# A change to a kernel

A Trainium2 kernel in raw Bass. Each change is traced through the code before it is run; then its result is given, and at the end why.

## The inputs

From the reference program:

~~~python
D_MODEL = 1024
BATCH = 1
SEQ = 512
DEPTH = 1
D_MIX = D_MODEL
D_A = D_MIX // 2
D_B = D_MIX - D_A
HEAD_A = 64
G_A = D_A // HEAD_A
HEAD_B = 64
H_B = D_B // HEAD_B
CHUNK = 128
DECAY_RANK = 64
ICLR_RANK = 64
LN_EPS = 1e-5
GN_EPS = 64e-5
ALPHA = (2 * DEPTH) ** 0.25
BETA = (8 * DEPTH) ** -0.25
N_COLS_A = 3 * D_A
N_COLS_B = 4 * D_B + DECAY_RANK + ICLR_RANK
N_COLS = N_COLS_A + N_COLS_B
DEPTH_2 = 2
CTX_LEN = 256
GRID_W = 64
N_MIXERS = 3
E_BRANCH = 2 * D_MODEL
MLA_HEADS = D_MODEL // 64
MLA_NOPE = 128
MLA_ROPE = 64
MLA_V = 128
MLA_WIDTH = MLA_HEADS * MLA_V
MLA_Q_RANK = D_MODEL // 4
MLA_KV_RANK = D_MODEL // 8
MLA_SPLITS = (MLA_Q_RANK, MLA_Q_RANK + MLA_KV_RANK, MLA_Q_RANK + MLA_KV_RANK + MLA_ROPE)
MLA_IN = MLA_Q_RANK + MLA_KV_RANK + MLA_ROPE + MLA_WIDTH
ROPE_BASE = 10000.0
Q_BLOCK = 128
S5_GROUP = 16
S5_GROUPS = E_BRANCH // S5_GROUP
S5_STATE = 64
S5_CHUNK = 128
DT_MIN = 0.001
DT_MAX = 0.1
CONV_WIDTH = 31
CONV_PAD = CONV_WIDTH // 2
def setup_inputs(seed=0):
    out = dict(first_inputs(seed))
    for name, value in second_inputs(seed + 1).items():
        if name != "x":
            out[name + "_2"] = value
    return out
def setup_inputs(seed=0):
    import zlib
    import numpy as np
    out = dict(_drawn_inputs(seed))
    spreads = {}
    factors = {'b_ada': 3.985,
     'ln_v_g': 8.0,
     'ln_v_b': 8.0,
     'b_spatial': 3.405,
     'w_up': 3.04,
     'k_k': 5.125,
     'k_a': 3.3,
     'gn_g': 7.695,
     'gn_b': 8.0,
     'ln_b': 2.761,
     'c_2': 2.767,
     'ctx_2': 8.0,
     'c_ctx_2': 8.0,
     'b_mod_2': 8.0,
     'mla_w_in_2': 2.946,
     'mla_q_norm_2': 8.0,
     'mla_kv_norm_2': 8.0,
     'mla_w_uq_2': 8.0,
     'mla_w_uk_2': 8.0,
     'mla_w_uv_2': 3.115,
     'mla_w_out_2': 3.155,
     's5_w_in_2': 4.412,
     's5_lam_re_2': 64.0,
     's5_lam_im_2': 64.0,
     's5_log_dt_2': 64.0,
     's5_b_re_2': 64.0,
     's5_b_im_2': 64.0,
     's5_c_re_2': 64.0,
     's5_c_im_2': 64.0,
     's5_d_2': 4.871,
     's5_w_glu_2': 4.421,
     's5_b_glu_2': 51.104,
     's5_w_out_2': 4.358}
    for name, (base, spread) in spreads.items():
        noise = np.random.default_rng([zlib.crc32(name.encode()), seed]).standard_normal(out[name].shape)
        drawn = base * np.exp(spread * noise) if base else spread * noise
        out[name] = __import__('jax').numpy.asarray(drawn.astype(out[name].dtype))
    for name, factor in factors.items():
        out[name] = (out[name] * factor).astype(out[name].dtype)
    return out
~~~

## The kernel

This version passes the check below. Parts that the changes do not touch are left out, as marked.

~~~python
import math
from contextlib import ExitStack
import numpy as np
import concourse.bass as bass
from concourse import mybir
ALU = mybir.AluOpType
ACT = mybir.ActivationFunctionType
AX = mybir.AxisListType
F32 = mybir.dt.float32
F32R = mybir.dt.float32r
P = 128
BANK = 512
D = 1024
KD = D // P
T = 512
CTX = 256
# ... lines 17 to 20 left out
HEAD = 64
NPAIR = D_B // P
CHUNK = 64
NCHUNK = T // CHUNK
W_IN_TILES = 29
IN_ORDER = [*range(4, 8), *range(0, 4), *range(8, W_IN_TILES)]
LEVELS = 5
# ... lines 28 to 34 left out
SOFTMAX_SCALE = (128 + 64) ** -0.5
GROUPS, STATE, GS = 128, 64, 16
PAIRS = GROUPS // 2
STEP = 8
C_LAT, C_CTX = T // STEP, CTX // STEP
C_ALL = C_CTX + C_LAT
SLOT = KD * P
RING = 6
# ... lines 43 to 49 stand in the diff
    ("c_2", KD), ("c_ctx_2", KD), ("b_mod_0", 3 * KD), ("b_mod_1", 3 * KD), ("ln_g_20", KD),
    ("ln_b_20", KD), ("ln_g_21", KD), ("ln_b_21", KD), ("q_norm", 2), ("kv_norm", 1),
# ... lines 52 to 57 left out
def constants():
    r = np.arange(P)
    row, col = r[:, None], r[None, :]
# ... lines 61 to 77 left out
    out["reset"] = np.tile((np.arange(T) % CHUNK != 0).astype(np.float32), (P, 1))
    pos = np.arange(T, dtype=np.float32)
    inv = (np.float32(10000.0) ** (-np.arange(16, dtype=np.float32) / np.float32(16))).astype(np.float32)
    ang_r = np.floor(pos / 64)[:, None] * inv
    ang_c = (pos % 64)[:, None] * inv
# ... lines 83 to 96 stand in the diff
    s += [("mla_in", i, SLOT, ("mla_in", i)) for i in range(4)]
    s += [("mla_in", i, SLOT, ("mla_in", i)) for i in range(4, 20)]
    s += [("mla_head", i, 768, ("head", i)) for i in range(HEADS)]
    s += [("mla_out", i, SLOT, ("mla_out", i)) for i in range(2 * KD)]
# ... lines 101 to 104 left out
class Count:
    def __init__(self, semaphore, table):
        self.semaphore, self.table, self.value = semaphore, table, 0
    def mark(self, *step):
        self.table[step] = (self.semaphore, self.value)
    def up(self, *step):
        self.value += 1
        if step:
            self.mark(*step)
        return self.value
def build(nc, io, known):
    stream = weight_stream()
    slot_of = {key: n for n, (_, _, _, key) in enumerate(stream)}
    memory = ExitStack()
    with memory:
        psum = memory.enter_context(nc.psum_tensor("psum", [P, 8, BANK], F32))
        pe_done = memory.enter_context(nc.semaphore("pe_done"))
        act_done = memory.enter_context(nc.semaphore("act_done"))
        dve_done = memory.enter_context(nc.semaphore("dve_done"))
        pool_done = memory.enter_context(nc.semaphore("pool_done"))
        done = {"pe": pe_done, "act": act_done, "dve": dve_done, "pool": pool_done}
        steps = {}
        pe_count, act_count = Count("pe", steps), Count("act", steps)
        dve_count, pool_count = Count("dve", steps), Count("pool", steps)
        def at(*step):
            who, count = known.get(step, ("pe", 1))
            return done[who], count
        small_loaded = memory.enter_context(nc.semaphore("small_loaded"))
        x_loaded = memory.enter_context(nc.semaphore("x_loaded"))
# ... lines 134 to 136 left out
        slot_loaded = [memory.enter_context(nc.semaphore(f"slot_loaded_{i}")) for i in range(RING)]
        s5_loaded = [memory.enter_context(nc.semaphore(f"s5_loaded_{i}")) for i in range(4)]
        lam_loaded = memory.enter_context(nc.semaphore("lam_loaded"))
        table_loaded = memory.enter_context(nc.semaphore("table_loaded"))
        lags_moved = [memory.enter_context(nc.semaphore(f"lags_moved_{i}")) for i in range(4)]
        def sb(stack, name, shape):
            return stack.enter_context(nc.sbuf_tensor(name, [P] + shape, F32))
        ring = sb(memory, "ring", [RING, SLOT])
        const = sb(memory, "const", [CONST_ROOM])
# ... lines 146 to 156 stand in the diff
                return const[:, n:n + CHUNK]
            n = MASKS.index(name)
# ... lines 159 to 164 stand in the diff
        def slot(key):
            return ring[:, slot_of[key] % RING, :]
        def tile_w(key, k, width=P):
            return slot(key)[:, k * width:(k + 1) * width]
        def need_slot(e, key):
            n = slot_of[key]
            e.wait_ge(slot_loaded[n % RING], 16 * (n // RING + 1))
        def bank(n, a=0, b=BANK):
            return psum[:, n, a:b]
        def flat(a, b):
            return psum[:, :, :].rearrange("p b n -> p (b n)")[:, a:b]
        def over(ap, n):
# ... lines 177 to 208 stand in the diff
                parts = [(flat(5 * BANK - CTX, 5 * BANK), 0, CTX), (flat(5 * BANK, 5 * BANK + T), CTX, T)]
            sums = flat(5 * BANK + T - tokens, 5 * BANK + T)
# ... lines 211 to 215 left out
                            ins = nc.tensor.matmul(o, mask("ones"), src[:, k, a:a + n],
                                                   start=(k == 0), stop=(k == KD - 1))
# ... lines 218 to 255 left out
        def split_weights(name, buffers, keys):
# ... lines 257 to 279 left out
            def pe_part(pe, u, out, values, first, last):
                pe.wait_ge(*at(name, "rest", u))
                for k in range(UNIT_K):
                    ks = slice(k * P, (k + 1) * P)
# ... lines 284 to 300 left out
        def start_dve(dve):
            for i, v in enumerate((LN_EPS, GN_EPS, NORM_EPS, 1e-12)):
                nc.vector.memset(eps[:, i:i + 1], v).then_inc(dve_done, 1)
# ... lines 304 to 351 stand in the diff
        uT = sb(gm, "uT", [4, T])
        gT = sb(gm, "gT", [4, T])
# ... lines 354 to 397 left out
        def project_dve(dve):
# ... lines 399 to 402 left out
            for i in range(17):
# ... lines 404 to 407 left out
                dst = rkvg[:, i, :] if i < 16 else wdad[:, :]
# ... lines 409 to 512 left out
        up = sb(rw, "up", [D_B])
# ... lines 514 to 537 left out
        def half(e):
            return slice(64 * e, 64 * e + 64)
# ... lines 540 to 545 left out
        def rwkv_start_dve(dve):
            nc.vector.tensor_scalar(kscale[:, 0, :], col("k_a"), -1.0, 1.0, ALU.mult, ALU.add).then_inc(dve_done, 1)
# ... lines 548 to 551 left out
        def rwkv_prep_pe(pe, q):
            if q == 0:
                pe.wait_ge(*at("tanh_wd"))
# ... lines 555 to 580 stand in the diff
                ins.then_inc(pe_done, 1)
                pe_count.up("rw", q, "turned", tt)
        def rwkv_prep_act(act, q):
# ... lines 584 to 586 left out
            nc.scalar.activation(a_cm[:, :], bank(0), ACT.Sigmoid, bias=col("w0", q)).then_inc(act_done, 1)
# ... lines 588 to 608 left out
        def rwkv_prep_dve(dve, q):
# ... lines 610 to 624 left out
            dve.wait_ge(dve_done, dve_count.up("rw", q, "G"))
            v.tensor_scalar(k_new[:, :], k_, col("k_k", q), None, ALU.mult).then_inc(dve_done, 1)
# ... lines 627 to 632 stand in the diff
            v.tensor_tensor(kk[:, :], k_new[:, :], tmp[:, :], ALU.mult).then_inc(dve_done, 1)
            dve.wait_ge(dve_done, dve_count.up())
            dve.wait_ge(*at("rw", q, "rate"))
            v.tensor_scalar(k_new[:, :], b_rate[:, :], col("k_a", q), kscale[:, 0, q:q + 1], ALU.mult, ALU.add).then_inc(dve_done, 1)
# ... lines 637 to 654 left out
            v.tensor_tensor(ke_cm[:, :], k_new[:, :], ke_cm[:, :], ALU.mult).then_inc(dve_done, 1)
# ... lines 656 to 662 stand in the diff
        def rwkv_unit_pe(pe, q):
# ... lines 664 to 692 left out
            for level in range(1, LEVELS + 1):
                last = level == LEVELS
# ... lines 695 to 713 left out
            for e in range(2):
                b = 4 * e + 1
                ZT, AKV = unit["ZT", e], unit["AKV", e]
                pe.wait_ge(*at("rw", q, "AKV_copied", e))
                pe.wait_ge(*at("rw", q, ("ZT", LEVELS), e))
                for tt in range(TT):
                    for part in range(2):
                        for odd in range(2):
                            h = half(odd)
                            src = tm[h, tt, 0, half(e)] if part == 0 else AKV[h, tt, :]
# ... lines 724 to 727 left out
            for e in range(2):
# ... lines 729 to 747 left out
                for tt in range(TT):
                    for odd in range(2):
                        rows = half(odd)
                        o = psum[half(e), 4 * odd, tt * HEAD:(tt + 1) * HEAD]
                        mm(o, W[rows, tt, 0:HEAD], tm[rows, tt, 1, half(e)], start=True, stop=True)
                    for part in range(2):
                        for odd in range(2):
                            rows = half(odd)
                            o = psum[half(e), 4 * odd, 256 + tt * HEAD:256 + (tt + 1) * HEAD]
                            lhs, rhs = ((tm[rows, tt, 1, half(e)], W[rows, tt, HEAD:P]),
                                        (tm[rows, tt, 2, half(e)], tm[rows, tt, 3, half(e)]))[part]
                            ins = mm(o, lhs, rhs, start=(part == 0), stop=(part == 1))
# ... lines 760 to 766 stand in the diff
                pe.wait_ge(*at("rw", q, "state_added", c))
                for e in range(2):
                    ins = mm(psum[half(e), 3 + 4 * odd, tt * CHUNK:(tt + 1) * CHUNK], states[half(e), c, :], r_read[half(e), cs],
# ... lines 770 to 773 left out
                if c < NCHUNK - 1:
                    for e in range(2):
                        ins = mm(psum[half(e), 5, c * HEAD:(c + 1) * HEAD], carry[half(e), c, :], states[half(e), c, :],
# ... lines 777 to 784 stand in the diff
                nc.scalar.activation(unit["AT", e][:, :, :], blocks(4 * e + 1), ACT.Copy).then_inc(act_done, 1)
                act.wait_ge(act_done, act_count.up("rw", q, "AT_copied", e))
            for level in range(1, LEVELS + 1):
                for e in range(2):
                    act.wait_ge(*at("rw", q, ("U", level), e))
                    nc.scalar.activation(unit["U", e][:, :, :], blocks(4 * e + 1), ACT.Copy).then_inc(act_done, 1)
                    act.wait_ge(act_done, act_count.up("rw", q, ("U_copied", level), e))
            for e in range(2):
                act.wait_ge(*at("rw", q, "AKV", e))
                nc.scalar.activation(unit["AKV", e][:, :, :], tt4(bank(4 * e, 0, 256)), ACT.Copy).then_inc(act_done, 1)
                act.wait_ge(act_done, act_count.up("rw", q, "AKV_copied", e))
            for e in range(2):
# ... lines 797 to 802 stand in the diff
                act.wait_ge(act_done, act_count.up("rw", q, "y_copied"))
# ... lines 804 to 814 left out
        def rwkv_unit_dve(dve, q):
# ... lines 816 to 863 left out
            for odd in range(2):
                v.tensor_tensor(carry[:, odd:NCHUNK:2, :], blocks(4 * odd), decay_eye[:, odd:NCHUNK:2, :],
                                ALU.add).then_inc(dve_done, 1)
                dve.wait_ge(dve_done, dve_count.up("rw", q, "carry"))
            for odd in range(2):
                v.tensor_copy(inject[:, odd:NCHUNK:2, :], tt4(bank(4 * odd, 256, 512))).then_inc(dve_done, 1)
# ... lines 870 to 872 left out
            for c in range(1, NCHUNK - 1):
                dve.wait_ge(*at("rw", q, "state_mm", c))
# ... lines 875 to 881 stand in the diff
                nc.tensor.matmul(bank(2 * (q % 2)), mask("block_ones"), rkvg[:, q, :], start=True, stop=True).then_inc(pe_done, 1)
                pe_count.up("gn", q, "sum")
                pe.wait_ge(*at("gn", q, "sq"))
                nc.tensor.matmul(bank(2 * (q % 2) + 1), mask("block_ones"), tmp[:, :], start=True, stop=True).then_inc(pe_done, 1)
                pe_count.up("gn", q, "ss")
        def group_norm_act(act):
            for q in range(NPAIR):
                act.wait_ge(*at("gn", q, "ss"))
                nc.scalar.activation(kk[:, :], bank(2 * (q % 2) + 1), ACT.Sqrt, bias=eps[:, 1:2], scale=1.0 / HEAD).then_inc(act_done, 1)
# ... lines 891 to 964 left out
        NPD = 2 * PAIRS
        power = sb(layers, "power", [2, NPD, STEP + 1])
        b_factor = sb(layers, "b_factor", [2, NPD])
        decay8 = sb(layers, "decay8", [NPD])
# ... lines 969 to 1016 left out
                        ins = nc.tensor.matmul(o, mask("ones"), sq3[:, 0, a:a + n], start=True, stop=True)
# ... lines 1018 to 1024 left out
                            ins = nc.tensor.matmul(o, mask("ones"), (sq3[:, 1, a:a + n], h2q[:, a:a + n])[i],
                                                   start=(i == 0), stop=(i == 1))
# ... lines 1027 to 1061 left out
            def tt(o, a, b, op):
                v.tensor_tensor(o, a, b, op).then_inc(dve_done, 1)
                dve.wait_ge(dve_done, dve_count.up())
# ... lines 1065 to 1442 left out
        s5 = ExitStack()
        TILE_PAIRS = PAIRS // KE
        TPD = 2 * TILE_PAIRS
        bc = sb(s5, "bc", [4, TPD, GS])
        b_bar = sb(s5, "b_bar", [2, 2, TPD, GS])
        b_bar_split = sb(s5, "b_bar_split", [2, TPD, 2, GS])
        c_pow = sb(s5, "c_pow", [2, 2, TPD, STEP + 1, GS])
# ... lines 1450 to 1457 stand in the diff
        skip = sb(s5, "skip", [PAIRS])
        eye = sb(s5, "eye", [GS])
        u_tm = ctxT[:, :, :].rearrange("p k t -> p (k t)").rearrange("p (b g s i) -> p b g s i", b=2, s=STEP, i=GS)
        b_bar = const[:, CONST_ROOM - 2 * TPD * GS:CONST_ROOM].rearrange("p (r t i) -> p r t i", r=2, i=GS)
        lags = const[:, 4 * P:4 * P + 2 * 4 * 240].rearrange("p (b g n) -> p b g n", b=2, n=240)
        mod_c, mod_s, zs = (dve_tmp[:, i * 4 * C_ALL:(i + 1) * 4 * C_ALL].rearrange("p (d r c) -> p d r c", d=2, r=2)
                            for i in range(3))
        def s5_start_dve(dve):
            v = nc.vector
            for k in range(KD):
                v.tensor_scalar(h3[:, k, :, 0:C_CTX], ctxT[:, k, :].rearrange("p (c s) -> p s c", s=STEP),
                                mods[1][:, KD + k, 0:1], mods[1][:, k, 0:1], ALU.mult, ALU.add).then_inc(dve_done, 1)
                dve.wait_ge(dve_done, dve_count.up())
# ... lines 1471 to 1476 stand in the diff
            dve.wait_ge(dve_done, dve_count.up())
        def tile_cols(m):
            return slice(m * TPD, (m + 1) * TPD)
        def b_bar_pool(pool, m):
            def tt(o, a, b, op, *key):
                nc.gpsimd.tensor_tensor(o, a, b, op).then_inc(pool_done, 1)
                pool.wait_ge(pool_done, pool_count.up(*key))
# ... lines 1484 to 1494 left out
        def b_pow_pool(pool, m):
            def tt(o, a, b, op, *key):
                nc.gpsimd.tensor_tensor(o, a, b, op).then_inc(pool_done, 1)
                pool.wait_ge(pool_done, pool_count.up(*key))
# ... lines 1499 to 1501 left out
            part = pool_tmp[:, :].rearrange("p (t s i) -> p t s i", t=TILE_PAIRS, s=STEP)
# ... lines 1503 to 1513 left out
        def c_pow_dve(dve, m, i):
# ... lines 1515 to 1522 left out
            part = dve_tmp[:, :].rearrange("p (t s i) -> p t s i", t=TPD, s=n)
# ... lines 1524 to 1580 left out
        def u_act(act, m, hf):
# ... lines 1582 to 1586 left out
            src = psum[0:C_ALL, hf, :].rearrange("p (s g i) -> p g s i", s=4, i=GS)
# ... lines 1588 to 1590 left out
        def b_split_act(act, m):
# ... lines 1592 to 1596 left out
            for e in range(2):
                nc.scalar.activation(b_bar_split[:, :, :, e, :], b_bar, ACT.Copy,
                                     scale=mask("block_ones")[:, 64 * e:64 * e + 1]).then_inc(act_done, 1)
# ... lines 1600 to 1617 left out
        def lags_dve(dve, m):
            if m >= KE:
                return
            rows = slice(0, 2 * GS)
            for hf in range(2):
# ... lines 1623 to 1625 left out
                src = psum[rows, 4, :].rearrange("p (g n) -> p g n", g=2)[:, :, 0:240]
# ... lines 1627 to 1637 left out
        def turn_pe(pe, n):
            m, pair = divmod(n, TILE_PAIRS)
# ... lines 1640 to 1656 left out
            for e in range(2):
                src = u_tm[0:C_ALL, m % 2, 2 * pair + e, :, :].rearrange("p s i -> p (s i)")
# ... lines 1659 to 1661 left out
        def turn_act(act, n):
            if n >= PAIRS:
                return
            act.wait_ge(*at("s5", "b_turned", n))
# ... lines 1666 to 1682 stand in the diff
            pe.wait_ge(*at("s5", "u_t", n))
            if n >= 1:
                pe.wait_ge(*at("s5", "x_read", n - 1))
            for d in range(2):
                for ri in range(2):
# ... lines 1688 to 1694 stand in the diff
            v = nc.vector
            m, pair = divmod(n, TILE_PAIRS)
            def tt(o, a, b, op, *key):
                v.tensor_tensor(o, a, b, op).then_inc(dve_done, 1)
                dve.wait_ge(dve_done, dve_count.up(*key))
            x = bank(6, 0, 4 * C_ALL).rearrange("p (d r c) -> p d r c", d=2, r=2)
# ... lines 1701 to 1725 stand in the diff
            if n >= 1:
                pe.wait_ge(*at("s5", "y_tm", n - 1))
# ... lines 1728 to 1739 stand in the diff
        def y_act(act, n):
            m, pair = divmod(n, TILE_PAIRS)
# ... lines 1742 to 1744 left out
            for e in range(2):
                g = 2 * pair + e
                nc.scalar.activation(y_tm[0:C_LAT, :, g * GS:(g + 1) * GS],
                                     psum[0:C_LAT, 5 + 2 * e, 0:P].rearrange("p (t i) -> p t i", i=GS), ACT.Copy).then_inc(act_done, 1)
# ... lines 1749 to 1783 left out
        def s5_act(act):
            u_act(act, 0, 0)
# ... lines 1786 to 1795 stand in the diff
                        u_act(act, m + 1, 0)
                    if pair == 2:
# ... lines 1798 to 1942 left out
        def output_sync(sp):
            for k in range(KD):
                sp.wait_ge(*at("ln3", "out", k))
                sp.dma_start(io["out"][:, k, :], z3[:, k, :]).then_inc(stored, 16)
            sp.wait_ge(stored, 16 * KD)
# ... lines 1948 to 1963 stand in the diff
                        sp.dma_start(up[64 * e2:64 * e2 + 64, :], io["up"][64 * e2:64 * e2 + 64, :]).then_inc(gmlp_loaded, 16)
                if n == slot_of[("mla_in", 4)]:
                    sp.wait_ge(*at("end", "first_block", "dve"))
                    sp.wait_ge(*at("end", "first_block", "pe"))
                    sp.wait_ge(*at("end", "first_block", "act"))
                    sp.dma_start(ctxT[:, :, :], io["ctxT"]).then_inc(ctx_loaded, 16)
                    sp.dma_start(lam, io["lam"]).then_inc(lam_loaded, 16)
# ... lines 1971 to 1978 left out
                        sp.wait_ge(*at("s5", "b_bar", tile))
                        sp.wait_ge(*at("s5", "c_pow", tile))
                        sp.dma_start(bc[:, :, :, :], io["bc"][tile + 1]).then_inc(table_loaded, 16)
                    sp.wait_ge(*at("s5", "lag", tile))
# ... lines 1983 to 1987 left out
                        sp.wait_ge(*at("s5", "y", TILE_PAIRS * (tile - 1) - 1))
# ... lines 1989 to 2051 left out
        def _(dve):
# ... lines 2053 to 2080 left out
            glu_dve(dve)
            s5_out_dve(dve)
# ... lines 2083 to 2088 stand in the diff
            for q in range(NPAIR):
                rwkv_unit_pool(pool, q)
            phase_end(pool, pool_count, "rwkv")
# ... lines 2092 to 2109 left out
    return np.concatenate([w, b, a, d, c], axis=-1)
# ... lines 2111 to 2127 left out
    o["w_ada"] = tiles(i["w_ada"], KD)
# ... lines 2129 to 2156 left out
OUT_SHAPE = (P, KD, T)
def program(nc, shapes, known):
    io = {name: nc.dram_tensor(f"in_{name}", shape, F32, kind="ExternalInput").ap() for name, shape in shapes.items()}
    io["lags"] = nc.dram_tensor("lags", (2, GS, 8, 240), F32, kind="Internal").ap()
    io["out"] = nc.dram_tensor("outT", OUT_SHAPE, F32, kind="ExternalOutput").ap()
# ... lines 2162 to 2173 left out
~~~

## The check

Each version is built for the chip and then run in the instruction-level simulator with its race detector on. The run must end, and the outputs must be finite and agree with the reference within bounds. A version can fail by a data race, a semaphore race, a deadlock, NaN or inf, wrong values, a read of memory that it has not written, or a refusal by the build. The simulator fills memory that was never written with NaN and refuses most reads of bytes that still belong to an earlier tile. The race detector takes semaphore waits and drains, with what follows from them, as order. Queue order serves between TensorE's matmuls and transposes, except in the row-tile case below; on another engine it does not order a compute instruction's write after an earlier compute instruction's read, whatever the distance. It also counts as data races, when nothing orders them, two engines on one PSUM bank and 32-partition quadrant, reads included; two matmuls from different row tiles of one tiling mode into one bank and quadrant; and two Pool instructions in which different Q7 cores both read or both write the same 16 partitions, the cores being counted from each operand's start partition. A wait on an engine's compute instruction covers its earlier compute instructions. Most reads of SBUF or PSUM bytes last written under another tensor's name are refused, padding included.

## Change 1, to the kernel above

~~~diff
--- before.py
+++ after.py
@@ -43,7 +43,7 @@
 MASKS = ["ident", "ones", "block_ones", "dup"]
 CHUNK_MASKS = ["diag2_lower", "diag2_upper", "incl_upper", "strict_upper",
                "level1", "level2", "level3", "level4", "level5"]
-TABLES = {"reset": T, "rope": T}
+TABLES = {"reset": T, "rope": T, "pick": 8}
 COLUMNS = [
     ("c", KD), ("b_ada", 3 * KD), ("mu_b", 17), ("w0", NPAIR), ("a0", NPAIR), ("k_k", NPAIR),
     ("k_a", NPAIR), ("r_k", NPAIR), ("gn_g", NPAIR), ("gn_b", NPAIR), ("ln_g", KD), ("ln_b", KD),
@@ -83,14 +83,21 @@
     ang = np.concatenate([ang_r, ang_r, ang_c, ang_c], axis=-1).astype(np.float32)
     sign = np.repeat(np.array([-1, 1, -1, 1], np.float32), 16)
     out["rope"] = np.concatenate([np.cos(ang).T, (np.sin(ang) * sign).T]).astype(np.float32)
+    out["pick"] = ((row // 32 == np.arange(8)[None, :] // 2) & (row % 32 == np.arange(8)[None, :] % 2)).astype(np.float32)
     return np.ascontiguousarray(np.concatenate([out[k] for k in MASKS + CHUNK_MASKS + list(TABLES)], axis=1))
 N_MASKS = len(MASKS) * P + len(CHUNK_MASKS) * CHUNK
 N_CONST = N_MASKS + sum(TABLES.values())
 N_LAGS, N_B_BAR = 2 * 8 * 240 // 2, 2 * 8 * GS
 CONST_ROOM = max(N_CONST, len(MASKS) * P + N_LAGS + N_B_BAR)
+FOUR = 4
+VECTOR_BATCHES = [[("ada", i) for i in (2 * n, 2 * n + 1, KD + 2 * n, KD + 2 * n + 1)] for n in range(4)]
+VECTOR_BATCHES += [[("ada", 2 * KD + FOUR * n + j) for j in range(FOUR)] for n in range(2)]
+VECTOR_BATCHES += [[(f"mod{layer}", FOUR * n + j) for j in range(FOUR)] for layer in range(2) for n in range(6)]
+FIRST_GATE, FIRST_MOD = 4, 6
 def weight_stream():
-    s = [("w_ada", i, SLOT, ("ada", i)) for i in range(3 * KD)]
+    s = [("w_ada", i, SLOT, key) for batch in VECTOR_BATCHES[:4] for key in batch for i in (key[1],)]
     s += [("w_in", i, SLOT, ("in", i)) for i in IN_ORDER]
+    s += [("w_ada", i, SLOT, ("ada", i)) for i in range(2 * KD, 3 * KD)]
     s += [("w_mod_0", i, SLOT, ("mod0", i)) for i in range(3 * KD)]
     s += [("w_mod_1", i, SLOT, ("mod1", i)) for i in range(3 * KD)]
     s += [("w_out", i, SLOT, ("out", i)) for i in range(KD)]
@@ -146,11 +153,9 @@
         cols = sb(memory, "cols", [N_COLUMNS])
         xT = sb(memory, "xT", [KD, T])
         eps = sb(memory, "eps", [4])
-        misc = sb(memory, "misc", [18 * KD])
+        misc = sb(memory, "misc", [15 * KD])
         ada = misc[:, 0:3 * KD]
         mods = [misc[:, (3 + 6 * i) * KD:(9 + 6 * i) * KD].rearrange("p (i v) -> p i v", v=2) for i in range(2)]
-        vec2 = misc[:, 15 * KD:17 * KD].rearrange("p (i v) -> p i v", v=2)
-        silu_c = misc[:, 17 * KD:18 * KD].unsqueeze(2)
         def mask(name):
             if name in CHUNK_MASKS:
                 n = len(MASKS) * P + CHUNK_MASKS.index(name) * CHUNK
@@ -159,6 +164,7 @@
             return const[:, n * P:(n + 1) * P]
         reset = const[:, N_MASKS:N_MASKS + T]
         rope = const[:, N_MASKS + T:N_MASKS + 2 * T]
+        pick = const[:, N_MASKS + 2 * T:N_MASKS + 2 * T + 8]
         def col(name, i=None):
             a, n = COLUMN_AT[name]
             return cols[:, a:a + n] if i is None else cols[:, a + i:a + i + 1]
@@ -177,32 +183,38 @@
             return ap.unsqueeze(1).broadcast_to([P, n, ap.shape[-1]])
         def along(ap, n):
             return ap.unsqueeze(2).broadcast_to([P, ap.shape[-1], n])
-        MOD_BATCH = 2 * 3 * KD // (2 * NPAIR)
-        def mod_batch(n):
-            layer, first_tile = divmod(n * MOD_BATCH, 3 * KD)
-            return layer, range(first_tile, first_tile + MOD_BATCH)
-        def mod2_pe(pe, n, bank_no, a, b):
-            layer, batch = mod_batch(n)
-            for j in range(a, b):
-                key = (f"mod{layer}", batch[j])
-                need_slot(pe, key)
-                for k in range(KD):
-                    ins = nc.tensor.matmul(bank(bank_no, 2 * j, 2 * j + 2), tile_w(key, k), vec2[:, k, :],
+        first = ExitStack()
+        vectors = sb(first, "vectors", [2, KD, 32])
+        vec_row = sb(first, "vec_row", [4, P])
+        def rows_pe(pe, n, out, ks=range(KD)):
+            batch = VECTOR_BATCHES[n]
+            if ks[0] == 0:
+                for key in batch:
+                    need_slot(pe, key)
+            for k in ks:
+                for j, key in enumerate(batch):
+                    ins = nc.tensor.matmul(out[32 * j:32 * j + 32, :], vectors[:, min(n // FIRST_MOD, 1), k, :], tile_w(key, k),
                                            start=(k == 0), stop=(k == KD - 1))
+            if ks[-1] == KD - 1:
                 ins.then_inc(pe_done, 1)
-                pe_count.up("free", slot_of[key])
-                pe_count.mark("mod2", n, "turned")
-        def mod2_dve(dve, n, bank_no):
-            layer, batch = mod_batch(n)
-            a, b = batch[0], batch[-1] + 1
-            dve.wait_ge(*at("mod2", n, "turned"))
-            nc.vector.tensor_tensor(mods[layer][:, a:b, :], bank(bank_no, 0, 2 * MOD_BATCH).rearrange("p (i v) -> p i v", v=2),
-                                    along(col(f"b_mod_{layer}")[:, a:b], 2), ALU.add).then_inc(dve_done, 1)
-            dve.wait_ge(dve_done, dve_count.up("mod2", n, "added"))
-            if b == 3 * KD:
-                nc.vector.tensor_scalar(mods[layer][:, KD:2 * KD, :], mods[layer][:, KD:2 * KD, :], 1.0, None,
-                                        ALU.add).then_inc(dve_done, 1)
-                dve.wait_ge(dve_done, dve_count.up("mod2", n, "added"))
+                pe_count.up("vec", n, "rows")
+                for key in batch:
+                    pe_count.mark("free", slot_of[key])
+        def turn_rows_pe(pe, n, row, out):
+            pe.wait_ge(*at("vec", n, "copied"))
+            nc.tensor.matmul(out, vec_row[:, row, :], pick, start=True, stop=True).then_inc(pe_done, 1)
+            pe_count.up("vec", n, "turned")
+        def add_rows_dve(dve, n, src):
+            layer, part = divmod(n - FIRST_MOD, 6)
+            a = FOUR * part
+            dst, bias = mods[layer][:, a:a + FOUR, :], along(col(f"b_mod_{layer}")[:, a:a + FOUR], 2)
+            dve.wait_ge(*at("vec", n, "turned"))
+            src = src.rearrange("p (i v) -> p i v", v=2)
+            if part in (2, 3):
+                nc.vector.scalar_tensor_tensor(out=dst, in0=src, scalar=1.0, in1=bias, op0=ALU.add, op1=ALU.add).then_inc(dve_done, 1)
+            else:
+                nc.vector.tensor_tensor(dst, src, bias, ALU.add).then_inc(dve_done, 1)
+            dve.wait_ge(dve_done, dve_count.up("vec", n, "added"))
         def layer_norm_cm(name, z, tokens, sq, stat, gain, shift, eps_col, outs):
             parts = [(flat(5 * BANK, 5 * BANK + T), 0, T)]
             if tokens > T:
@@ -304,48 +316,51 @@
                 dve.wait_ge(dve_done, dve_count.up())
             dve.wait_ge(small_loaded, 32)
             dve_count.mark("eps")
-        first = ExitStack()
         hT = sb(first, "hT", [KD, T])
-        ada_row = hT[:, 0:6, :].rearrange("p k t -> p (k t)")
+        def vectors_pool(pool):
+            nc.gpsimd.memset(vectors[:, :, :, :], 0.0).then_inc(pool_done, 1)
+            pool_count.up("vectors_zero")
         def ada_act(act):
-            act.wait_ge(small_loaded, 32)
-            nc.scalar.activation(silu_c[:, :, 0], col("c"), ACT.Silu).then_inc(act_done, 1)
-            act.wait_ge(act_done, act_count.up())
-            for i, name in enumerate(("c_ctx_2", "c_2")):
-                nc.scalar.activation(vec2[:, :, i], col(name), ACT.Silu).then_inc(act_done, 1)
-                act.wait_ge(act_done, act_count.up("vectors"))
+            act.wait_ge(small_loaded, 16)
+            act.wait_ge(*at("vectors_zero"))
+            for dst, name in ((vectors[:, 0, :, 0], "c"), (vectors[:, 1, :, 0], "c_ctx_2"), (vectors[:, 1, :, 1], "c_2")):
+                nc.scalar.activation(dst, col(name), ACT.Silu).then_inc(act_done, 1)
+                act_count.up("vectors", name)
         def ada_pe(pe):
-            pe.wait_ge(*at("vectors"))
-            for i in range(3 * KD):
-                need_slot(pe, ("ada", i))
-                for k in range(KD):
-                    ins = nc.tensor.matmul(psum[0:1, i // 4, (i % 4) * P:(i % 4 + 1) * P], silu_c[:, k, :],
-                                           tile_w(("ada", i), k), start=(k == 0), stop=(k == KD - 1))
-                ins.then_inc(pe_done, 1)
-                pe_count.up("free", slot_of[("ada", i)])
-                pe_count.mark("ada", "sum", i)
-            for n in range(6):
-                pe.wait_ge(*at("ada", "row", n))
-                for i in range(4 * n, 4 * n + 4):
-                    ins = nc.tensor.matmul(bank(7, i, i + 1), ada_row[0:1, i * P:(i + 1) * P], mask("ones")[0:1, 0:1],
-                                           start=True, stop=True)
-            ins.then_inc(pe_done, 1)
-            pe_count.up("ada", "turned")
+            pe.wait_ge(*at("vectors", "c"))
+            pe.wait_ge(small_loaded, 32)
+            for n in range(4):
+                rows_pe(pe, n, bank(7, n * P, (n + 1) * P))
+                turn_rows_pe(pe, n, n, bank(6, 8 * n, 8 * n + 8))
         def ada_dve(dve):
-            for n in range(6):
-                dve.wait_ge(*at("ada", "sum", 4 * n + 3))
-                nc.vector.tensor_copy(ada_row[0:1, n * BANK:(n + 1) * BANK], psum[0:1, n, :]).then_inc(dve_done, 1)
-                dve.wait_ge(dve_done, dve_count.up("ada", "row", n))
-            dve.wait_ge(*at("ada", "turned"))
-            nc.vector.tensor_tensor(ada, bank(7, 0, 3 * KD), col("b_ada"), ALU.add).then_inc(dve_done, 1)
-            dve.wait_ge(dve_done, dve_count.up())
-            nc.vector.tensor_scalar(ada[:, KD:2 * KD], ada[:, KD:2 * KD], 1.0, None, ALU.add).then_inc(dve_done, 1)
-            dve.wait_ge(dve_done, dve_count.up())
-            dve.wait_ge(x_loaded, 16)
-            for k in range(KD):
-                nc.vector.tensor_scalar(hT[:, k, :], xT[:, k, :], ada[:, KD + k:KD + k + 1],
-                                        ada[:, k:k + 1], ALU.mult, ALU.add).then_inc(dve_done, 1)
-                dve.wait_ge(dve_done, dve_count.up("hT", k))
+            for n in range(4):
+                dve.wait_ge(*at("vec", n, "rows"))
+                nc.vector.tensor_copy(vec_row[:, n, :], bank(7, n * P, (n + 1) * P)).then_inc(dve_done, 1)
+                dve_count.up("vec", n, "copied")
+                shift, scale = (slice(i * KD + 2 * n, i * KD + 2 * n + 2) for i in range(2))
+                dve.wait_ge(*at("vec", n, "turned"))
+                nc.vector.tensor_tensor(ada[:, shift], bank(6, 8 * n, 8 * n + 4)[:, 0:4:2], col("b_ada")[:, shift],
+                                        ALU.add).then_inc(dve_done, 1)
+                dve_count.up()
+                nc.vector.scalar_tensor_tensor(out=ada[:, scale], in0=bank(6, 8 * n + 4, 8 * n + 8)[:, 0:4:2], scalar=1.0,
+                                               in1=col("b_ada")[:, scale], op0=ALU.add, op1=ALU.add).then_inc(dve_done, 1)
+                dve.wait_ge(dve_done, dve_count.up())
+                dve.wait_ge(x_loaded, 16)
+                for k in (2 * n, 2 * n + 1):
+                    nc.vector.tensor_scalar(hT[:, k, :], xT[:, k, :], ada[:, KD + k:KD + k + 1],
+                                            ada[:, k:k + 1], ALU.mult, ALU.add).then_inc(dve_done, 1)
+                    dve_count.up("hT", k)
+        def gate_dve(dve):
+            for n in range(2):
+                dve.wait_ge(*at("vec", FIRST_GATE + n, "turned"))
+                gate = slice(2 * KD + FOUR * n, 2 * KD + FOUR * n + FOUR)
+                nc.vector.tensor_tensor(ada[:, gate], turned_rows(n)[:, 0:8:2], col("b_ada")[:, gate], ALU.add).then_inc(dve_done, 1)
+                dve.wait_ge(dve_done, dve_count.up("vec", FIRST_GATE + n, "added"))
+        def turned_rows(i):
+            return bank(7, 3 * P + 8 * i, 3 * P + 8 * i + 8)
+        def prep_batches(q):
+            first_mod = FIRST_MOD + 3 * q
+            return (FIRST_GATE, FIRST_GATE + 1, first_mod) if q == 0 else (first_mod,)
         rkvg = sb(first, "rkvg", [16, T])
         wdad = sb(first, "wdad", [T])
         gm = ExitStack()
@@ -555,26 +570,28 @@
                 pe.wait_ge(gmlp_loaded, 16 * 6)
             cs = slice(q * P, (q + 1) * P)
             if q > 0:
-                pe.wait_ge(*at("mod2", 2 * q - 1, "added"))
+                pe.wait_ge(*at("vec", FIRST_MOD + 3 * q - 1, "added"))
                 pe.wait_ge(*at("rw", q - 1, "y_copied"))
                 pe.wait_ge(*at("rw", q - 1, "state_added", NCHUNK - 1))
             nc.tensor.matmul(bank(0), up[0:64, cs], wdad[0:64, :], start=True, stop=True).then_inc(pe_done, 1)
             pe_count.up("rw", q, "w_raw")
             nc.tensor.matmul(bank(1), up[64:128, cs], wdad[64:128, :], start=True, stop=True).then_inc(pe_done, 1)
             pe_count.up("rw", q, "a_raw")
-            mod2_pe(pe, 2 * q, 7, 0, 1)
+            for i, n in enumerate(prep_batches(q)):
+                rows_pe(pe, n, bank(7, i * P, (i + 1) * P))
             pe.wait_ge(*at("rw", q, "k_sq"))
             nc.tensor.matmul(bank(2), mask("block_ones"), tmp[:, :], start=True, stop=True).then_inc(pe_done, 1)
             pe_count.up("rw", q, "k_ss")
-            mod2_pe(pe, 2 * q, 7, 1, MOD_BATCH - 1)
+            for i, n in enumerate(prep_batches(q)):
+                turn_rows_pe(pe, n, i, turned_rows(i))
             pe.wait_ge(*at("rw", q, "rk"))
             nc.tensor.matmul(bank(3), mask("block_ones"), tmp[:, :], start=True, stop=True).then_inc(pe_done, 1)
             pe_count.up("rw", q, "rk_sum")
-            mod2_pe(pe, 2 * q, 7, MOD_BATCH - 1, MOD_BATCH)
             pe.wait_ge(*at("rw", q, "operands"))
             for tt in range(TT):
                 if tt == TT - 1:
-                    pe.wait_ge(*at("mod2", 2 * q, "added"))
+                    for n in prep_batches(q):
+                        pe.wait_ge(*at("vec", n, "added"))
                 ts = slice(tt * P, (tt + 1) * P)
                 for n, src in enumerate((a_cm[:, ts], be_cm[:, ts], ke_cm[:, ts], rkvg[:, 8 + q, ts])):
                     ins = nc.tensor.transpose(bank(4 + tt, n * P, (n + 1) * P), src, mask("ident"))
@@ -627,6 +644,10 @@
             dve.wait_ge(dve_done, dve_count.up())
             v.tensor_tensor(tmp[:, :], k_new[:, :], k_new[:, :], ALU.mult).then_inc(dve_done, 1)
             dve.wait_ge(dve_done, dve_count.up("rw", q, "k_sq"))
+            for i, n in enumerate(prep_batches(q)):
+                dve.wait_ge(*at("vec", n, "rows"))
+                v.tensor_copy(vec_row[:, i, :], bank(7, i * P, (i + 1) * P)).then_inc(dve_done, 1)
+                dve_count.up("vec", n, "copied")
             dve.wait_ge(*at("rw", q, "k_norm"))
             v.reciprocal(tmp[:, :], kk[:, :]).then_inc(dve_done, 1)
             dve.wait_ge(dve_done, dve_count.up())
@@ -656,7 +677,9 @@
             dve.wait_ge(dve_done, dve_count.up())
             v.tensor_tensor(r_, r_, g_cm[:, :], ALU.mult).then_inc(dve_done, 1)
             dve.wait_ge(dve_done, dve_count.up("rw", q, "operands"))
-            mod2_dve(dve, 2 * q, 7)
+            if q == 0:
+                gate_dve(dve)
+            add_rows_dve(dve, FIRST_MOD + 3 * q, turned_rows(len(prep_batches(q)) - 1))
             dve.wait_ge(*at("rw", q, "rk_sum"))
             v.tensor_tensor(k_, bank(3), v_, ALU.mult).then_inc(dve_done, 1)
             dve.wait_ge(dve_done, dve_count.up("rw", q, "bonus"))
@@ -760,7 +783,8 @@
                 ins.then_inc(pe_done, 1)
                 pe_count.up("rw", q, "chunks", e)
             pe_count.mark("rw", q, "unit_mm")
-            mod2_pe(pe, 2 * q + 1, 1, 0, 1)
+            loop_batches = (FIRST_MOD + 3 * q + 1, FIRST_MOD + 3 * q + 2)
+            rows_pe(pe, loop_batches[0], bank(1, 0, P))
             for c in range(1, NCHUNK):
                 tt, odd = divmod(c, 2)
                 cs = slice(c * CHUNK, (c + 1) * CHUNK)
@@ -777,8 +801,10 @@
                                  start=True, stop=True)
                     ins.then_inc(pe_done, 1)
                     pe_count.up("rw", q, "state_mm", c)
-                if c < MOD_BATCH:
-                    mod2_pe(pe, 2 * q + 1, 1, c, c + 1)
+                if c <= 4:
+                    rows_pe(pe, loop_batches[1], bank(1, P, 2 * P), range(2 * c - 2, 2 * c))
+                if c >= 5 and c < NCHUNK - 1:
+                    turn_rows_pe(pe, loop_batches[c - 5], 3 if c == 5 else 0, bank(1, 2 * P + 8 * c, 2 * P + 8 * c + 8))
         def rwkv_unit_act(act, q):
             for e in range(2):
                 act.wait_ge(*at("rw", q, "AT"))
@@ -797,6 +823,11 @@
                 act.wait_ge(*at("rw", q, "W", e))
                 nc.scalar.activation(unit["W", e][:, :, :], tt4(bank(4 * e + 1)), ACT.Copy).then_inc(act_done, 1)
                 act.wait_ge(act_done, act_count.up("rw", q, "W_copied", e))
+            for i in range(2):
+                n = FIRST_MOD + 3 * q + 1 + i
+                act.wait_ge(*at("vec", n, "rows"))
+                nc.scalar.activation(vec_row[:, (3, 0)[i], :], bank(1, i * P, (i + 1) * P), ACT.Copy).then_inc(act_done, 1)
+                act_count.up("vec", n, "copied")
             act.wait_ge(*at("rw", q, "y"))
             for odd in range(2):
                 nc.scalar.activation(by_parity(rkvg[:, q, :], odd), blocks(3 + 4 * odd), ACT.Copy).then_inc(act_done, 1)
@@ -875,7 +906,8 @@
                 v.tensor_tensor(states[:, c + 1, :], bank(5, c * HEAD, (c + 1) * HEAD), inject[:, c, :],
                                 ALU.add).then_inc(dve_done, 1)
                 dve.wait_ge(dve_done, dve_count.up("rw", q, "state_added", c + 1))
-            mod2_dve(dve, 2 * q + 1, 1)
+            for i in range(2):
+                add_rows_dve(dve, FIRST_MOD + 3 * q + 1 + i, bank(1, 2 * P + 8 * (5 + i), 2 * P + 8 * (6 + i)))
         def group_norm_pe(pe):
             for q in range(NPAIR):
                 pe.wait_ge(*at("rw", q, "y_copied"))
@@ -1450,8 +1482,9 @@
         b_pow = sb(s5, "b_pow", [2, 2, TPD, STEP, GS])
         pool_tmp = sb(s5, "pool_tmp", [512])
         table = sb(s5, "table", [2, 2, TPD, C_ALL])
+        decay = sb(s5, "decay", [4, C_ALL])
         b_pow_t = sb(s5, "b_pow_t", [2, 4, P])
-        u_t = sb(s5, "u_t", [2, 2, 2, C_ALL])
+        u_t = sb(s5, "u_t", [2, 2, C_CTX + C_ALL])
         x_in = sb(s5, "x_in", [2, 2, 2, C_LAT])
         lag_m = sb(s5, "lag_m", [2, 2 * TILE_PAIRS, P])
         y_tm = sb(s5, "y_tm", [STEP, P])
@@ -1471,6 +1504,8 @@
                 v.tensor_scalar(h3[:, k, :, C_CTX:C_ALL], xT[:, k, :].rearrange("p (c s) -> p s c", s=STEP),
                                 mods[1][:, KD + k, 1:2], mods[1][:, k, 1:2], ALU.mult, ALU.add).then_inc(dve_done, 1)
                 dve.wait_ge(dve_done, dve_count.up("h3", k))
+            v.memset(decay[:, :, 0:1], 0.0).then_inc(dve_done, 1)
+            dve.wait_ge(dve_done, dve_count.up())
             dve.wait_ge(small_loaded, 48)
             v.tensor_tensor(eye[0:2 * GS, :], mask("ident")[0:2 * GS, 0:GS], mask("ident")[0:2 * GS, GS:2 * GS],
                             ALU.add).then_inc(dve_done, 1)
@@ -1666,17 +1701,27 @@
             if n >= 2:
                 act.wait_ge(*at("s5", "x", n - 2))
             nc.scalar.activation(b_pow_t[:, n % 2, :, :], bank(2).rearrange("p (j c) -> p j c", j=4), ACT.Copy).then_inc(act_done, 1)
-            act.wait_ge(act_done, act_count.up("s5", "b_pow_t", n))
+            act_count.up("s5", "b_pow_t", n)
             act.wait_ge(*at("s5", "u_turned", n))
             if n >= 2:
                 act.wait_ge(*at("s5", "y", n - 2))
             src = bank(3, 0, 2 * C_ALL).rearrange("p (e c) -> p e c", e=2)
-            nc.scalar.activation(u_t[:, n % 2, 0, :, :], src, ACT.Copy).then_inc(act_done, 1)
-            act.wait_ge(act_done, act_count.up())
-            nc.scalar.activation(u_t[:, n % 2, 1, :, 0:C_CTX], src[:, :, C_CTX - 1::-1], ACT.Copy).then_inc(act_done, 1)
-            act.wait_ge(act_done, act_count.up())
-            nc.scalar.activation(u_t[:, n % 2, 1, :, C_CTX:C_ALL], src[:, :, C_ALL - 1:C_CTX - 1:-1], ACT.Copy).then_inc(act_done, 1)
-            act.wait_ge(act_done, act_count.up("s5", "u_t", n))
+            nc.scalar.activation(u_t[:, n % 2, :, 0:C_ALL], src, ACT.Copy).then_inc(act_done, 1)
+            act_count.up()
+            nc.scalar.activation(u_t[:, n % 2, :, C_ALL:C_ALL + C_CTX], src[:, :, 0:C_CTX], ACT.Copy).then_inc(act_done, 1)
+            act_count.up("s5", "u_t", n)
+        def decay_act(act, n):
+            if n >= PAIRS:
+                return
+            if n >= 1:
+                act.wait_ge(*at("s5", "scanned", n - 1))
+            for d in range(2):
+                nc.scalar.activation(decay[:, 2 * d:2 * d + 2, 1:C_ALL], over(mask("ones")[:, 1:C_ALL], 2), ACT.Copy,
+                                     scale=decay8[:, 2 * n + d:2 * n + d + 1]).then_inc(act_done, 1)
+                act_count.up("s5", "decay", n)
+        def u_seq(n, d, e):
+            last = C_CTX + C_ALL - 1
+            return u_t[:, n % 2, e, 0:C_ALL] if d == 0 else u_t[:, n % 2, e, last:last - C_ALL:-1]
         def x_pe(pe, n):
             if n >= PAIRS:
                 return
@@ -1688,7 +1733,7 @@
                     j = 2 * d + ri
                     for e in range(2):
                         ins = nc.tensor.matmul(psum[half(e), 6, j * C_ALL:(j + 1) * C_ALL],
-                                               b_pow_t[:, n % 2, j, half(e)], u_t[:, n % 2, d, e, :], start=True, stop=True)
+                                               b_pow_t[:, n % 2, j, half(e)], u_seq(n, d, e), start=True, stop=True)
             ins.then_inc(pe_done, 1)
             pe_count.up("s5", "x", n)
         def state_dve(dve, n):
@@ -1701,25 +1746,30 @@
             both_parts = lambda i, a, b: (table[:, m % 2, i, 2 * pair:2 * pair + 2, a:b].unsqueeze(2)
                                           .broadcast_to([P, 2, 2, b - a]))
             dve.wait_ge(*at("s5", "x", n))
-            tt(mod_c, x, both_parts(0, 0, C_ALL), ALU.mult)
+            v.tensor_tensor(mod_c, x, both_parts(0, 0, C_ALL), ALU.mult).then_inc(dve_done, 1)
+            dve_count.up()
             tt(mod_s, x, both_parts(1, 0, C_ALL), ALU.mult, "s5", "x_read", n)
-            tt(mod_c[:, :, 0, :], mod_c[:, :, 0, :], mod_s[:, :, 1, :], ALU.add)
+            v.tensor_tensor(mod_c[:, :, 0, :], mod_c[:, :, 0, :], mod_s[:, :, 1, :], ALU.add).then_inc(dve_done, 1)
+            dve_count.up()
             tt(mod_c[:, :, 1, :], mod_c[:, :, 1, :], mod_s[:, :, 0, :], ALU.subtract)
-            for d in range(2):
-                decay = decay8[:, 2 * n + d:2 * n + d + 1].broadcast_to([P, C_ALL])
-                for ri in range(2):
-                    v.tensor_tensor_scan(zs[:, d, ri, :], decay, mod_c[:, d, ri, :], 0.0, ALU.mult, ALU.add).then_inc(dve_done, 1)
-                    dve.wait_ge(dve_done, dve_count.up())
+            dve.wait_ge(*at("s5", "decay", n))
+            flat3 = lambda ap: ap.rearrange("p d r c -> p (d r c)")
+            v.tensor_tensor_scan(flat3(zs), decay[:, :, :].rearrange("p j c -> p (j c)"), flat3(mod_c), 0.0,
+                                 ALU.mult, ALU.add).then_inc(dve_done, 1)
+            dve.wait_ge(dve_done, dve_count.up("s5", "scanned", n))
             a, b = C_CTX - 1, C_ALL - 1
-            tt(mod_c[:, :, :, 0:C_LAT], zs[:, :, :, a:b], both_parts(0, a, b), ALU.mult)
+            v.tensor_tensor(mod_c[:, :, :, 0:C_LAT], zs[:, :, :, a:b], both_parts(0, a, b), ALU.mult).then_inc(dve_done, 1)
+            dve_count.up()
             tt(mod_s[:, :, :, 0:C_LAT], zs[:, :, :, a:b], both_parts(1, a, b), ALU.mult)
             if n >= 2:
                 dve.wait_ge(*at("s5", "y", n - 2))
             for d in range(2):
                 for ri, op in enumerate((ALU.subtract, ALU.add)):
                     o = x_in[:, n % 2, d, ri, :]
-                    o = o if d == 0 else o[:, ::-1]
-                    tt(o, mod_c[:, d, ri, 0:C_LAT], mod_s[:, d, 1 - ri, 0:C_LAT], op, "s5", "x_in", n)
+                    v.tensor_tensor(o if d == 0 else o[:, ::-1], mod_c[:, d, ri, 0:C_LAT], mod_s[:, d, 1 - ri, 0:C_LAT],
+                                    op).then_inc(dve_done, 1)
+                    dve_count.up("s5", "x_in", n)
+            dve.wait_ge(*at("s5", "x_in", n))
         def y_pe(pe, n):
             m, pair = divmod(n, TILE_PAIRS)
             pe.wait_ge(*at("s5", "x_in", n))
@@ -1728,12 +1778,13 @@
             if pair == 0:
                 pe.wait_ge(lags_moved[2 + m % 2], 16 * 8 * (m // 2 + 1))
             cp = c_pow[:, m % 2, :, :, :, :]
+            out = [psum[0:C_LAT, 5 + 2 * e, 0:P] for e in range(2)]
             for e in range(2):
-                o = psum[0:C_LAT, 5 + 2 * e, 0:P]
-                nc.tensor.matmul(o, u_t[:, n % 2, 0, e, C_CTX:C_ALL], lag_m[:, m % 2, 2 * pair + e, :], start=True, stop=False)
-                for d, lo in ((0, 1), (1, 0)):
-                    for ri in range(2):
-                        ins = nc.tensor.matmul(o, x_in[half(e), n % 2, d, ri, :], cp[half(e), ri, 2 * pair + d, lo:lo + STEP, :],
+                nc.tensor.matmul(out[e], u_t[:, n % 2, e, C_CTX:C_ALL], lag_m[:, m % 2, 2 * pair + e, :], start=True, stop=False)
+            for d, lo in ((0, 1), (1, 0)):
+                for ri in range(2):
+                    for e in range(2):
+                        ins = nc.tensor.matmul(out[e], x_in[half(e), n % 2, d, ri, :], cp[half(e), ri, 2 * pair + d, lo:lo + STEP, :],
                                                start=False, stop=(d == 1 and ri == 1))
             ins.then_inc(pe_done, 1)
             pe_count.up("s5", "y", n)
@@ -1786,10 +1837,12 @@
             u_act(act, 0, 1)
             b_split_act(act, 0)
             turn_act(act, 0)
+            decay_act(act, 0)
             for m in range(KE):
                 for pair in range(TILE_PAIRS):
                     n = m * TILE_PAIRS + pair
                     turn_act(act, n + 1)
+                    decay_act(act, n + 1)
                     if pair == 0 and m > 0:
                         y_turn_act(act, m - 1)
                     if pair == 1:
@@ -1948,16 +2001,18 @@
         block = memory.enter_context(nc.Block())
         @block.sync
         def _(sp):
-            sp.dma_start(const[:, 0:N_CONST], io["const"]).then_inc(small_loaded, 16)
             sp.dma_start(cols[:, :], io["cols"]).then_inc(small_loaded, 16)
-            sp.dma_start(xT[:, :, :], io["xT"]).then_inc(x_loaded, 16)
             for n, (tensor, i, floats, _) in enumerate(stream):
+                if n == FOUR:
+                    sp.wait_ge(small_loaded, 16)
+                    sp.dma_start(const[:, 0:N_CONST], io["const"]).then_inc(small_loaded, 16)
+                    sp.dma_start(xT[:, :, :], io["xT"]).then_inc(x_loaded, 16)
                 if n == 8:
                     sp.dma_start(lnv[:, :, :], io["lnv"].partition_broadcast(P)).then_inc(gmlp_loaded, 16)
                     sp.dma_start(w_sp[:, :, :], io["w_sp"]).then_inc(gmlp_loaded, 16)
                     for e2 in range(2):
                         sp.dma_start(b_sp[64 * e2:64 * e2 + 64, :, :], io["b_sp"][e2].partition_broadcast(64)).then_inc(gmlp_loaded, 16)
-                if n == slot_of[("mod0", RING - 1)]:
+                if n == slot_of[("ada", 2 * KD + RING - 1)]:
                     for who in ("pe", "act", "dve"):
                         sp.wait_ge(*at("end", "projections", who))
                     for e2 in range(2):
@@ -2083,6 +2138,7 @@
             ln3_dve(dve)
         @block.gpsimd
         def _(pool):
+            vectors_pool(pool)
             project_pool(pool)
             mask_pool(pool)
             phase_end(pool, pool_count, "projections")
~~~

### Trace

1. Hunks in order.
- Constants: table `pick` (8 columns), `VECTOR_BATCHES` (18 batches of 4 tiles), weight stream reordered.
- `misc` shrinks to 15·KD; `vec2` and `silu_c` go; `vectors` [2, 8, 32] and `vec_row` [4, 128] are new.
- `rows_pe`, `turn_rows_pe`, `add_rows_dve` replace `mod2_pe` and `mod2_dve`.
- Ada phase: Pool memset of `vectors`, three Silu, rows in bank 7, turned values in bank 6, `hT` written per batch; `gate_dve`.
- RWKV prep: rows and turned rows in bank 7, DVE copies to `vec_row`.
- RWKV unit: rows and turned rows in bank 1, ACT copies, DVE adds.
- S5: `decay` buffer, `u_t` reshaped, one merged scan, self-waits dropped, `y_pe` reordered.
- Sync: `cols` first, `const` and `xT` at n == 4, `up` load moved.

2. Loading. `small_loaded` reaches 16 from `cols` alone, because SP runs `sp.wait_ge(small_loaded, 16)` before issuing `const`. So ACT's wait for 16 means `cols`, and PE's wait for 32 means `const`, which holds `pick`. `vectors` is zeroed by Pool, and ACT waits `vectors_zero` before the Silu writes. Batch 0 takes stream entries 0 to 3 and batch 1 entries 4 to 7, in ring slots 4, 5, 0, 1. Slots 0 and 1 are marked free after batch 0, so a ring of 6 admits batches of 4.

3. `rows_pe` shapes. The stationary operand is [128, 32], the moving one [128, 128], and the output is partitions 32j to 32j+32. Four groups are open in one bank, each on its own quadrant. The Trainium skill, "PSUM — Partial Sum Buffer", states that a first matmul clears bits only over the quadrants it writes, so the groups are independent. `turn_rows_pe` gives out[p, c] = `vec_row[32*(c//2) + c%2, p]`, which is tile c//2, vector c%2, as the `[:, 0:4:2]` reads expect.

4. Ada loop, bank 7 and bank 6. Does PE rows n+1 in bank 7 meet the DVE copy of rows n? PE passes `pe.wait_ge(*at("vec", n, "copied"))` in `turn_rows_pe` first, which closes it. Does turn n+1 into bank 6 meet DVE's two reads of `bank(6, 8 * n, ...)`? It waits `("vec", n+1, "copied")`, a later DVE instruction that covers both reads. DVE reads bank 6 while PE writes bank 7: different banks. The `hT` ops follow `dve.wait_ge(dve_done, dve_count.up())`, which covers both `ada` writes.

5. Prep, q = 0, bank 7. PE writes batches 4, 5, 6 back to back into columns 0:128, 128:256, 256:384, all four quadrants, each with its own increment. DVE, after `k_sq`, waits `("vec", 4, "rows")` and copies `bank(7, 0, P)`. Is PE then finished with bank 7? That wait covers batch 4 only. Batches 5 and 6 come later on PE and wait only for weight slots. The earlier DVE waits in `rwkv_prep_dve` are left out, but no PE step after batch 6 can be among them: the next, `k_ss`, waits on `k_sq` itself. So the copy of batch 4 is unordered with the matmuls of batches 5 and 6 in the same bank and quadrants.

6. Same place, turning. `turn_rows_pe(pe, 4, 0, turned_rows(0))` writes bank 7 columns 384:392 after `("vec", 4, "copied")` only. DVE's copies of batches 5 and 6 read bank 7 next, waiting on `rows`, which precedes that turn. Nothing orders them against it. The same PSUM page says a different address in one bank and quadrant still collides, and the check counts it as a data race. For q = 1 to 3 there is one batch, so rows, copy, turn and add form a chain, and `pe.wait_ge(*at("vec", n, "added"))` guards the transpose into bank 7.

7. `gate_dve`, q = 0. It waits `("vec", 4, "turned")` and reads bank 7 while turns 5 and 6 may be in flight. Earlier DVE waited `k_norm`, which follows `k_ss` but not the turns. Other waits may be in lines left out, so this one stays open and does not decide the verdict.

8. Unit loop, bank 1, every q. With q = 0 the batches are 7 and 8. PE writes batch 7 into `bank(1, 0, P)` and increments. It then writes batch 8 into `bank(1, P, 2 * P)` in pieces at c = 1 to 4, k = 0:2, 2:4, 4:6, 6:8. ACT waits `("vec", 7, "rows")` and at once reads `bank(1, 0, P)` on all 128 partitions. Is that read ordered with the pieces of batch 8? ACT's last wait covers PE up to batch 7. PE in trips 1 to 4 waits on `state_added`, a DVE step, and first waits `("vec", 7, "copied")` at c = 5. The printed DVE loop waits only on `state_mm`. No path links the ACT read with those matmuls: a second bank conflict, repeated for q = 1, 2, 3.

9. Rest of that loop. The turn at c = 5 writes columns 296:304 after `copied` 7 only, while ACT's copy of batch 8 reads `bank(1, P, 2 * P)` after `rows` 8, so those two are unordered as well. DVE's first add waits `turned` 7, but it already waited `state_mm` 6; the turn at c = 6 is issued after that step, so the read at 296:304 is unordered with the write at 304:312. Column indices agree: 256 + 8·5 and 256 + 8·6 on both sides.

10. S5 values. `decay[:, :, 0]` is zeroed, so the merged scan restarts at each of the four runs of 96, equal to the old initial 0.0. `u_t` holds ctx, lat, ctx in 128 columns; `u_seq` for d = 1 runs 127 down to 32, giving ctx reversed and then lat reversed, as before. `decay_act` n waits `scanned` n−1 before overwriting, and the scan waits `decay` n, marked at the second activation.

11. S5 order. The dropped DVE self-waits pair instructions with disjoint outputs; `mod_c[:, :, 0, :]` and `mod_c[:, :, 1, :]` each read the other half of `mod_s`, and the following `tt` wait covers both. `dve.wait_ge(*at("s5", "x_in", n))` closes the reads before the next trip's writes. In `y_pe` the two row tiles write banks 5 and 7. Growth is 1536 bytes for `decay` less 1024 for `u_t`; `first` gains 4 KiB; the total cannot be formed from the printed lines.

12. Weighing. No build refusal follows from the printed lines, and steps 2 to 4 close. The first unordered pair met is in RWKV prep at q = 0: DVE reading bank 7 against PE writing it, steps 5 and 6. The missing order is in the waits, so it holds on every schedule. Steps 8 and 9 repeat the fault in bank 1. The forecast is a PSUM bank conflict, reported as a data race.

Verdict before the run: it fails with a data race (chance of passing: 4 in 100).

### Result

The version failed with a data race.

~~~text
PsumBankConflict: PSUM bank conflict (core 0): PE WRITE(psum) and the earlier DVE READ(psum) both use PSUM bank 7, partitions 0-31, and nothing orders them: the earlier instruction is DVE instruction #97 and engine PE is only synchronized with DVE instructions through #89.
Prior Instruction I-18186 : DVE TensorCopy wait:S[pe_done]>=69 out=[dt.float32@vec_row_set:[[512, 128], [1, 128]]] in=[dt.float32@psum_set+3584:[[4096, 128], [1, 128]]]  update:S[dve_done]++1
Current Instruction I-2060 :  PE Matmult wait:S[slot_loaded_4]>=144 out=[dt.float32@psum_set+3712:[[4096, 32], [1, 128]]] in=[dt.float32@ring_set+1024:[[6144, 128], [1, 128]], dt.float32@vectors_set:[[512, 128], [1, 32]]] start_tensor_calc=True stop_tensor_calc=False tile_size=(128, 32) tile_position=(0, 0) 
  Fi
~~~

## Trying a fix

Step 5 holds: DVE #97 is the batch 4 copy at 3584, and I-2060 writes batch 5 at 3712, bank 7, with PE ordered only through #89. Rows, copies, turns and adds need separation per bank; steps 6 to 9 need it too. Waits keep the layout.

~~~diff
--- before.py
+++ after.py
@@ -353,5 +353,5 @@
         def gate_dve(dve):
             for n in range(2):
-                dve.wait_ge(*at("vec", FIRST_GATE + n, "turned"))
+                dve.wait_ge(*at("vec", prep_batches(0)[-1], "turned"))
                 gate = slice(2 * KD + FOUR * n, 2 * KD + FOUR * n + FOUR)
                 nc.vector.tensor_tensor(ada[:, gate], turned_rows(n)[:, 0:8:2], col("b_ada")[:, gate], ALU.add).then_inc(dve_done, 1)
@@ -584,4 +584,5 @@
             pe_count.up("rw", q, "k_ss")
             for i, n in enumerate(prep_batches(q)):
+                pe.wait_ge(*at("vec", prep_batches(q)[-1], "copied"))
                 turn_rows_pe(pe, n, i, turned_rows(i))
             pe.wait_ge(*at("rw", q, "rk"))
@@ -646,5 +647,5 @@
             dve.wait_ge(dve_done, dve_count.up("rw", q, "k_sq"))
             for i, n in enumerate(prep_batches(q)):
-                dve.wait_ge(*at("vec", n, "rows"))
+                dve.wait_ge(*at("vec", prep_batches(q)[-1], "rows"))
                 v.tensor_copy(vec_row[:, i, :], bank(7, i * P, (i + 1) * P)).then_inc(dve_done, 1)
                 dve_count.up("vec", n, "copied")
@@ -805,4 +806,5 @@
                     rows_pe(pe, loop_batches[1], bank(1, P, 2 * P), range(2 * c - 2, 2 * c))
                 if c >= 5 and c < NCHUNK - 1:
+                    pe.wait_ge(*at("vec", loop_batches[1], "copied"))
                     turn_rows_pe(pe, loop_batches[c - 5], 3 if c == 5 else 0, bank(1, 2 * P + 8 * c, 2 * P + 8 * c + 8))
         def rwkv_unit_act(act, q):
@@ -826,5 +828,5 @@
             for i in range(2):
                 n = FIRST_MOD + 3 * q + 1 + i
-                act.wait_ge(*at("vec", n, "rows"))
+                act.wait_ge(*at("vec", FIRST_MOD + 3 * q + 2, "rows"))
                 nc.scalar.activation(vec_row[:, (3, 0)[i], :], bank(1, i * P, (i + 1) * P), ACT.Copy).then_inc(act_done, 1)
                 act_count.up("vec", n, "copied")
@@ -908,4 +910,5 @@
                 dve.wait_ge(dve_done, dve_count.up("rw", q, "state_added", c + 1))
             for i in range(2):
+                dve.wait_ge(*at("vec", FIRST_MOD + 3 * q + 2, "turned"))
                 add_rows_dve(dve, FIRST_MOD + 3 * q + 1 + i, bank(1, 2 * P + 8 * (5 + i), 2 * P + 8 * (6 + i)))
         def group_norm_pe(pe):
~~~

Each reader now waits for the last batch's rows or turn, and each turn waits for the last copy, so banks 7 and 1 alternate between PE and one reader. No new cycle appears: PE reaches trip 4 through DVE's state_added steps, which do not need the ACT copies in the printed lines. No tensor grows. What remains is a later fault in the S5 part or a left-out dependence, which the early stop could have hidden; passing is likely. Chance of passing: 80 in 100.

The patched version passed the check.

The pass confirms that the set of waits leaves no reported conflict in banks 7 and 1; the patched version was not run on a chip. It cures the fault. No run tested the bank 1 waits alone, so their need rests on the trace. What it gives up is the overlap of an early batch's copy with later row matmuls, which separate banks could keep; whether a bank is free for that at either place depends on lines left out.

## Why change 1 failed

The rule is in the message and in the Trainium skill, "PSUM — Partial Sum Buffer": two engines that access one bank and quadrant at the same time collide even at disjoint columns, so the accesses must be ordered. The kernel before the change was protected because its `("mod2", n, "turned")` mark ended on the batch's last matmul. By the same page a collision of the two on a chip ends the run with status 1004, and the colliding read mostly returns wrong data (not run on a chip).

The trace in hindsight. Step 5 decided it and named the reported pair. Step 6's race is closed by the wait for the last batch's copy. Step 7 stayed open on left-out lines; the message does not settle it, but the patched version waits for the last batch's `turned` before both gate reads. The bank 1 conflicts of steps 8 and 9 were not reported, as the message names the earlier pair only; the patched version orders them by waits on the second loop batch. Step 2's slot reuse rests on unprinted SP waits. The open space total of step 11 is settled, since the kernel was built and ran.

To carry over. When several matmul batches are packed into different columns of one PSUM bank and another engine reads them batch by batch, check each read against every PE write to that bank and quadrant. For each pair, the read must be ordered after the write or the write after the read; otherwise the two need separate banks or separate quadrants.
